# A change to a kernel

A Trainium2 kernel in raw Bass. Each change is traced through the code before it is run; then its result is given, and at the end why.

## The inputs

From the reference program:

~~~python
D_MODEL = 1024
BATCH = 1
SEQ = 1024
DEPTH = 1
D_MIX = 2 * D_MODEL
D_A = D_MIX // 2
D_B = D_MIX - D_A
A_GROUPS = 8
A_GROUP_DIM = D_A // A_GROUPS
A_CHUNK = 128
B_HEADS = 4
B_DK = D_B // 2 // B_HEADS
B_DV = D_B // B_HEADS
B_GATE_RANK = 16
B_GATE_TAU = 16.0
B_CHUNK = 64
D_IN = 3 * D_A + 2 * B_HEADS * B_DK + 2 * D_B + B_GATE_RANK
EPS = 1e-6
_first_inputs = first_inputs
_narrow_inputs = first_inputs
D_PLE = 256
M_HEADS = 4
M_HEAD_DIM = 128
M_WIDTH = M_HEADS * M_HEAD_DIM
M_CONV = 5
M_CHUNK = 64
N_GATE = 4 * M_HEADS
A_HEADS = 8
A_KV_HEADS = 2
A_HEAD_DIM = 64
A_WIDTH = A_HEADS * A_HEAD_DIM
A_KV_WIDTH = A_KV_HEADS * A_HEAD_DIM
A_GROUP = A_HEADS // A_KV_HEADS
WINDOW = 128
A_BLOCK = 128
MIX_WIDTH = M_WIDTH + A_WIDTH
IN_WIDTH = 4 * M_WIDTH + N_GATE + A_WIDTH + 2 * A_KV_WIDTH
D_FF = ((-(-8 * D_MODEL // 3) + 255) // 256) * 256
ALPHA = (2 * DEPTH) ** 0.25
BETA = (8 * DEPTH) ** -0.25
LN_EPS = 1e-5
MH_EPS = 1e-6
_first_inputs_2 = second_inputs
def setup_inputs(seed=0):
    out = dict(first_inputs(seed))
    for name, value in second_inputs(seed + 1).items():
        if name != "x":
            out[name + "_2"] = value
    for name, value in third_inputs(seed + 2).items():
        if name != "x":
            out[name + "_3"] = value
    return out
def setup_inputs(seed=0):
    import zlib
    import numpy as np
    out = dict(_drawn_inputs(seed))
    spreads = {}
    factors = {}
    for name, (base, spread) in spreads.items():
        noise = np.random.default_rng([zlib.crc32(name.encode()), seed]).standard_normal(out[name].shape)
        drawn = base * np.exp(spread * noise) if base else spread * noise
        out[name] = __import__('jax').numpy.asarray(drawn.astype(out[name].dtype))
    for name, factor in factors.items():
        out[name] = (out[name] * factor).astype(out[name].dtype)
    return out
~~~

## The kernel

This version passes the check below. Parts that the changes do not touch are left out, as marked.

~~~python
import math
from contextlib import ExitStack
import concourse.bass as bass
from concourse import mybir
P = 128
S = 1024
HALF = 512
DT = 8
F32 = mybir.dt.float32
F32R = mybir.dt.float32r
ACT = mybir.ActivationFunctionType
ALU = mybir.AluOpType
# ... lines 13 to 15 left out
GATE_ROWS = 36
TAPS = 5
PAD = TAPS // 2
BIG = 1.0e30
LINE = 256
PLACES = {}
class Phase:
# ... lines 23 to 34 left out
    def sb(self, name, shape, dt=F32):
        if self.side == "left" and 4 * math.prod(shape[1:]) % LINE == 0:
            gap = -((self.nc.sbuf_base + 31) // 32 * 32) % LINE
            if gap:
                self.stack.enter_context(self.nc.sbuf_tensor(f"{self.name}_{name}_gap", [P, gap // 4], F32, side=self.side))
# ... lines 40 to 43 left out
    def ps(self, name, shape, dt=F32):
        return self.stack.enter_context(self.nc.psum_tensor(f"{self.name}_{name}", shape, dt))
# ... lines 46 to 85 left out
def split_low(nc, ve, blocks, rounded, split_done, done=0):
# ... lines 87 to 390 left out
    return Stage(w, DT, rhs, NB, act=copy, dve=convolve, late=silu, pads=PAD)
def copy_stage(nc, w, rhs, NB, dst, func=ACT.Copy):
    return Stage(w, DT, rhs, NB, act=lambda n, acc, tmp: nc.scalar.activation(dst[:, n, :], acc[:], func))
# ... lines 394 to 408 left out
    def __init__(self, ph, name, pair, weights, takes, plan, slots=2, lead=8.0, ahead=None, fetched=False, after=None, opens=None, steps=False):
        self.opens, self.stepped = opens, ph.sem(f"{name}_stepped") if steps else None
        self.nc, self.pair, self.weights, self.takes, self.plan, self.slots, self.lead = ph.nc, pair, weights, takes, plan, slots, lead
# ... lines 412 to 496 left out
    def __init__(self, ph, name, feed, taps_of, bias_of, out_of, before=None, slots=2):
        self.nc, self.feed, self.taps_of, self.bias_of, self.out_of, self.before, self.slots = ph.nc, feed, taps_of, bias_of, out_of, before, slots
# ... lines 499 to 567 left out
M_H, M_DH = 4, 128
# ... lines 569 to 571 left out
class RowNorm:
    STEP, SQUARES = 0.62, 6
# ... lines 574 to 578 left out
        self.sums, self.free, self.second_at, self.halves = sums, free, second_at, halves
# ... lines 580 to 599 left out
        tile, before = self.sums
# ... lines 601 to 729 left out
    def __init__(self, nc, ph, consts, bank, inside, x, pair, block_sum, g, b, first=None):
# ... lines 731 to 735 left out
        self.first, self.weights_at, self.wait = first, 12.6, self.split.wait
# ... lines 737 to 758 left out
        self.nc, self.bank, self.w, self.source, self.base, self.pair = nc, bank, w, source, base, pair
# ... lines 760 to 887 left out
        self.nc, self.plan, self.sources, self.slots, self.begin, self.step = nc, plan, sources, slots, begin, step
# ... lines 889 to 959 left out
        self.nc, self.plan, self.weights = nc, plan, weights
# ... lines 961 to 974 left out
class FastLeadInputs:
# ... lines 976 to 990 left out
    def bias(self, o, k):
# ... lines 992 to 1000 left out
    def rounding(self, o, se):
        for k in range(FAST_ROWS):
# ... lines 1003 to 1009 left out
            bias = self.bias(o, k)
# ... lines 1011 to 1017 left out
    def lowering(self, o, ve):
        for k in range(FAST_ROWS):
# ... lines 1020 to 1030 left out
            bias, high = self.bias(o, k), self.inputs.high[o][:, k]
# ... lines 1032 to 1121 left out
        self.nc, self.plan, self.inputs, self.weights, self.hidden, self.space = nc, plan, inputs, weights, hidden, space
# ... lines 1123 to 1201 left out
    bank = [space[:, i * HALF:(i + 1) * HALF] for i in range(8)]
# ... lines 1203 to 1208 left out
    def __init__(self, nc, ph, name, tiles, sources, out, stored, begin, step, each, before=4.5, free=None):
        self.nc, self.tiles, self.sources, self.out, self.stored, self.free = nc, tiles, sources, out, stored, free
        self.begin, self.step, self.each, self.before = begin, step, each, before
# ... lines 1212 to 1334 left out
        self.nc, self.plan, self.source, self.slots, self.begin, self.step = nc, plan, source, slots, begin, step
# ... lines 1336 to 1417 left out
    def __init__(self, nc, ph, plan, inputs, weights, space, tail=0):
        self.nc, self.plan, self.inputs, self.weights, self.space, self.tail = nc, plan, inputs, weights, space, tail
# ... lines 1420 to 1450 left out
class GatedWeights(FastWeights):
# ... lines 1452 to 1454 left out
        self.quarter = quarter
# ... lines 1456 to 1461 left out
    def loads(self, sp):
# ... lines 1463 to 1471 left out
        for n in range(self.plan.ups, len(self.plan.order)):
# ... lines 1473 to 1479 left out
            sp.dma_start(tile, self.quarter(sp, *self.plan.order[n])).then_inc(self.tile_landed[i], 16)
# ... lines 1481 to 1503 left out
        for n, (at, opens, steps, halves, out, width, ready) in enumerate(self.jobs):
# ... lines 1505 to 1511 left out
        for n, (at, opens, steps, halves, out, width, ready) in enumerate(self.jobs):
# ... lines 1513 to 1522 left out
        for n, (at, opens, steps, halves, out, width, ready) in enumerate(self.jobs):
# ... lines 1524 to 1532 left out
GLA_H, GLA_DV, GLA_C = 4, 256, 64
# ... lines 1534 to 1552 left out
def first_head(nc, d, consts, const_loads, cols, x, h, pair, logits, ahead, after):
    RING, TILE, R = 6, 5.6, 16
    v = x
    with Phase(nc, "b1_head") as ph:
# ... lines 1557 to 1562 left out
        bank = [ph.ps(f"bank{i}", [P, HALF]) for i in range(8)]
# ... lines 1564 to 1585 left out
        with nc.Block() as block:
# ... lines 1587 to 1654 left out
            def _(se):
# ... lines 1656 to 1669 left out
                def softening():
                    for n, i, u, c in units:
# ... lines 1672 to 1675 left out
                        nc.scalar.activation(soft[:, n, c], total[u % 2][:], ACT.Abs, bias=ba[:, n:n + 1]).then_inc(magnitude, 1)
                    for n in range(GLA_H):
                        yield soft_at + 2.0 * n
                        se.wait_ge(magnitude, 2 * n + 2)
                        nc.scalar.activation(soft[:, n, :], soft[:, n, :], ACT.Exp, scale=-1.0).then_inc(exp_done, 1)
                    for n in range(GLA_H):
                        yield soft_at + 10.0 + 2.0 * n
                        se.wait_ge(exp_done, n + 1)
                        nc.scalar.activation(soft[:, n, :], soft[:, n, :], ACT.Ln, bias=1.0).then_inc(soft_ready, 1)
# ... lines 1685 to 1692 left out
            def _(ve):
# ... lines 1694 to 1698 left out
                def constants():
                    yield -5.0
                    nc.vector.memset(resets[:], 1.0)
                    ve.drain()
# ... lines 1703 to 1725 left out
class LinearAttention:
    HALFS, UNITS, SPAN = 2 * GLA_H, 4 * GLA_H, 22.0
    def __init__(self, nc, ph, consts, cols, logits, v, qk, feed, heads_at, blocks_of):
        self.nc, self.logits, self.v, self.qk, self.feed, self.heads_at, self.blocks_of = nc, logits, v, qk, feed, heads_at, blocks_of
        self.ident, self.le, self.bg = consts["ident"], consts["le"], cols["b_norm_g"]
        def slots(name, shape, n=2):
# ... lines 1732 to 1738 left out
        self.turned, self.sc, self.kv, self.ot = (ph.ps(name, [P, HALF]) for name in ("turned", "sc", "kv", "ot"))
# ... lines 1740 to 1742 left out
        self.kv_ready, self.state_done, self.o_ready = (ph.sem("gla_kv_ready"), ph.sem("gla_state_done"), ph.sem("gla_o_ready"))
# ... lines 1744 to 1755 left out
    def arguments(self, ve):
        for u in range(self.HALFS):
# ... lines 1758 to 1763 left out
            self.nc.vector.tensor_tensor(self.chunks(kd[:]), b4[:, :, P - 1:P].broadcast_to([P, 4, P]), b4, ALU.subtract).then_inc(self.arg_set, 1)
            yield self.at(u) - 11.3
            self.nc.vector.tensor_tensor(qe[:].rearrange("p (n c) -> p n c", c=GLA_C), b2,
                                         b2[:, :, GLA_C // 2 - 1:GLA_C // 2].broadcast_to([P, 8, GLA_C]), ALU.subtract).then_inc(self.arg_set, 1)
# ... lines 1768 to 1772 left out
    def exponentials(self, se):
        for u in range(self.HALFS):
            i = u % 2
            b = self.logits[:, u // 2, self.span(u)]
            for m, (dst, src, scale, args) in enumerate(((self.kd[i], self.kd[i][:], 1.0, 1), (self.ke[i], self.qe[i][:], -1.0, 2),
                                                         (self.qe[i], self.qe[i][:], 1.0, 2), (self.ex[i], self.ex[i][:], 1.0, 4),
                                                         (self.qb[i], b, 1.0, 4))):
                yield self.at(u) - 11.0 + 0.7 * m
                se.wait_ge(self.arg_set, 4 * u + args)
                self.nc.scalar.activation(dst[:], src, ACT.Exp, scale=scale / 16.0).then_inc(self.exped, 1)
            yield self.at(u) - 7.5
            self.nc.scalar.activation(self.decay[i][:], self.chunks(b)[:, :, P - 1], ACT.Exp, scale=1.0 / 16.0).then_inc(self.exped, 1)
# ... lines 1785 to 1833 left out
    def products(self, pe):
        for w in range(self.UNITS):
            u, h, i = w // 2, w // 4, (w // 2) % 2
            for p in self.updates(w):
                yield self.unit_at(w) + 0.45 * (p % 2)
                if p % 2 == 0:
                    pe.wait_ge(self.kdt_ready, u + 1)
                    if w:
                        pe.wait_ge(self.state_done, self.made(w))
# ... lines 1843 to 1845 left out
            for p in (2 * (w % 4), 2 * (w % 4) + 1):
# ... lines 1847 to 1854 left out
                if p:
                    pe.wait_ge(self.state_done, 7 * h + p)
# ... lines 1857 to 1863 left out
    def states(self, ve):
        for w in range(self.UNITS):
            h = w // 4
            for p in self.updates(w):
# ... lines 1868 to 1872 left out
                n, kv = 7 * h + p, self.kv[:, (p % 2) * GLA_DV:(p % 2 + 1) * GLA_DV]
                if p == 0:
                    self.nc.vector.tensor_copy(self.state[n % 3][:], kv).then_inc(self.state_done, 1)
                else:
                    ve.wait_ge(self.state_done, n)
                    ve.wait_ge(self.exped, 6 * (w // 2) + 6)
                    self.nc.vector.scalar_tensor_tensor(out=self.state[n % 3][:], in0=self.state[(n - 1) % 3][:],
                                                        scalar=self.decay[(w // 2) % 2][:, p % 4:p % 4 + 1], in1=kv,
                                                        op0=ALU.mult, op1=ALU.add).then_inc(self.state_done, 1)
    def sizes(self, se):
        for w in range(self.UNITS):
# ... lines 1884 to 1891 left out
            se.drain()
            self.nc.scalar.activation(self.ss[w % 2][:], self.ss[w % 2][:], ACT.Sqrt, bias=1e-6).then_inc(self.std_ready, 1)
# ... lines 1894 to 1941 left out
        weights = [d["w_bgate"][n] if kind == "g" else d["w_qk"][n + (GLA_H if kind == "k" else 0)] for kind, n in order]
# ... lines 1943 to 1968 left out
def spatial_gates(nc, d, consts, cols, pair, qk, out, ahead, after):
    RING, TILE, G, T = 8, 5.6, 8, 4
    with Phase(nc, "sgu") as ph:
# ... lines 1972 to 2012 left out
        with nc.Block() as block:
            @block.sync
            def _(sp):
# ... lines 2016 to 2028 left out
                def small():
                    yield 1.0
                    sp.dma_start(ws[:].rearrange("p g t -> p (g t)"), d["w_sT"]).then_inc(ws_landed, 16)
                    sp.dma_start(shift[:].rearrange("p g t -> p (g t)"), d["b_s"].broadcast_to([P, G * P])).then_inc(bs_landed, 16)
# ... lines 2033 to 2080 left out
            def _(se):
# ... lines 2082 to 2100 left out
                def roots():
                    for j in range(2):
                        yield norm_at[j] + 2.0
                        se.wait_ge(mv_ready, T * j + T)
                        nc.scalar.activation(rstd[:, T * j:T * j + T], mv[:, T * j:T * j + T, 1], ACT.Sqrt, bias=1e-6).then_inc(std_ready, 1)
# ... lines 2106 to 2199 left out
def seven_out(nc, d, consts, first, second, y, high_over, low_over, ahead):
# ... lines 2201 to 2217 left out
    with Phase(nc, "b1_out") as ph:
# ... lines 2219 to 2233 left out
        def quarter(p, i, j):
# ... lines 2235 to 2247 left out
        with nc.Block() as block:
# ... lines 2249 to 2278 left out
            def _(se):
# ... lines 2280 to 2299 left out
                def copies(o, place, done):
                    for p in range(FAST_ROWS):
                        yield plan.end(p, o) + 0.1
                        ready(se, p, o)
                        nc.scalar.activation(quarter(p, *place), bank(p, o), ACT.Copy).then_inc(done, 1)
# ... lines 2305 to 2307 left out
            def _(ve):
# ... lines 2309 to 2327 left out
                def after(count):
# ... lines 2329 to 2346 left out
                def joining():
                    for p in range(FAST_ROWS):
# ... lines 2349 to 2352 left out
                        nc.vector.tensor_tensor(middle, middle, y[:, 2 * p + 1:2 * p + 2, right].broadcast_to([P, 2, HALF]), ALU.add).then_inc(joined, 1)
                at = plan.pass_at(1) + 7.0
                weave(weights(), operands(), difference("T3", at, "B22", "B12", ALU.subtract, split(2)), difference("T1", at + 13.5, "B12", "B11", ALU.subtract, after(0)),
                      difference("T2", at + 27.0, "T3", "B11", ALU.add, after(1)), difference("T4", at + 40.5, "B21", "T2", ALU.subtract, after(2)),
# ... lines 2357 to 2360 left out
def head_stage(nc, name, consts, x, y, pair, norm_of, w_gates, ga, gb, w_v, v_take, rows_of, ahead, after, rows_late=15.0):
    R, NV = GATE_ROWS, HALF
    with Phase(nc, name) as ph:
        raw = ahead.raw
        wh, wl = ph.sb("wh", [P, DT, NV], F32R), ph.sb("wl", [P, DT, NV], F32R)
        bank = [ph.ps(f"bank{i}", [P, HALF]) for i in range(8)]
# ... lines 2367 to 2387 left out
        with nc.Block() as block:
            @block.sync
            def _(sp):
                def weights():
# ... lines 2392 to 2398 left out
                    for i in range(2):
                        yield w_at + 2.0 * DT + 3.0 + 2.0 * i
                        sp.wait_ge(w_low, DT - 1 + i)
                        ahead.fetch(sp, i, after[i])
# ... lines 2403 to 2443 left out
            def _(se):
# ... lines 2445 to 2449 left out
                def gates():
# ... lines 2451 to 2456 left out
                    se.drain().then_inc(gates_done, 1)
# ... lines 2458 to 2474 left out
def mlstm_rows(nc, ph, tiles, gi, gf, cols, consts, dram, col_out, turned, gates_done):
# ... lines 2476 to 2479 left out
    before = ph.sb("before", [R, NCH])
# ... lines 2481 to 2484 left out
    args_ready = ph.sem("args_ready")
# ... lines 2486 to 2492 left out
    def soften(se):
        se.wait_ge(gates_done, 1)
        nc.scalar.activation(soft[:], gf[:], ACT.Abs, bias=bf[0:R, :])
        se.drain()
        nc.scalar.activation(soft[:], soft[:], ACT.Exp, scale=-1.0)
        se.drain()
        nc.scalar.activation(soft[:], soft[:], ACT.Ln, bias=1.0).then_inc(soft_ready, 1)
    def exponentials(se):
        se.wait_ge(args_ready, 1)
        for i in (1, 2):
            nc.scalar.activation(quant[i][:], quant[i][:], ACT.Exp)
        nc.scalar.activation(quant[3][:], m[:], ACT.Exp, scale=-1.0)
        nc.scalar.activation(decay[:], decay[:], ACT.Exp)
        se.drain().then_inc(exps_done, 1)
# ... lines 2507 to 2510 left out
    def arguments(ve):
# ... lines 2512 to 2519 left out
        ve.drain()
        ve.wait_ge(soft_ready, 1)
        nc.vector.tensor_tensor(lf[:], lf[:], soft[:], ALU.subtract)
        ve.drain()
# ... lines 2524 to 2527 left out
        ve.drain()
# ... lines 2529 to 2537 left out
        ve.drain()
        nc.vector.tensor_tensor(ends[:, 2, :], ends[:, 0, :], ends[:, 1, :], ALU.subtract)
        ve.drain()
        nc.vector.tensor_tensor(decay[:], ends[:, 2, :], before[:], ALU.add)
        nc.vector.tensor_tensor(chunks(quant[1][:]), chunks(rel[:]), before[:, :, None].broadcast_to([R, NCH, P]), ALU.add)
        nc.vector.tensor_tensor(chunks(quant[2][:]), chunks(quant[0][:]), ends[:, 2, :, None].broadcast_to([R, NCH, P]), ALU.add)
        ve.drain().then_inc(args_ready, 1)
# ... lines 2545 to 2557 left out
    return Aside((soften, exponentials, columns_out), arguments, turn, store)
class HalfHeads:
    def __init__(self, nc, ph, consts, dram, gate_cols, qk, first_weights):
        self.nc, self.dram, self.gate_cols, self.qk = nc, dram, gate_cols, qk
        self.masks = (consts["m_mask_f"], consts["m_mask_b"])
        self.weights = [first_weights[:].rearrange("p (a c) -> p a c", a=2)]
        self.queries = [ph.sb("queries0", [P, 2, HALF])]
        self.landed = [ph.sem(f"rows_landed{i}") for i in range(3)]
        self.args_ready, self.exp_ready, self.queries_ready = ph.sem("args_ready"), ph.sem("weights_ready"), ph.sem("queries_ready")
# ... lines 2567 to 2570 left out
    def load(self, sp, n):
        h, i = n // 2, n % 2
        for dr in range(2):
            row, c = slice(32 * dr + h, 32 * dr + h + 1), slice((i ^ dr) * HALF, ((i ^ dr) + 1) * HALF)
            sp.dma_start(self.weights[n % 3][:, dr, :], self.dram["m_rel"][row, c].broadcast_to([P, HALF])).then_inc(self.landed[n % 3], 16)
            sp.dma_start(self.queries[n % 3][:, dr, :], self.dram["m_inter"][row, c].broadcast_to([P, HALF])).then_inc(self.landed[n % 3], 16)
    def weigh(self, pool, n):
        nc, h, i = self.nc, n // 2, n % 2
        pool.wait_ge(self.landed[n % 3], 64 * (n // 3) + 64)
        slots = [self.weights[n % 3][:, dr, :].rearrange("p (n c) -> p n c", c=P) for dr in range(2)]
        for dr in range(2):
            c0 = (i ^ dr) * DT // 2
            nc.gpsimd.tensor_tensor(slots[dr], slots[dr], self.gate_cols[:, 0, c0:c0 + DT // 2, 32 * dr + h:32 * dr + h + 1].broadcast_to(
                [P, DT // 2, P]), ALU.add)
        pool.drain()
        for dr in range(2):
            nc.gpsimd.tensor_tensor(slots[dr], slots[dr], self.masks[dr][:, None, :].broadcast_to([P, DT // 2, P]),
                                    ALU.add).then_inc(self.args_ready, 1)
        for dr in range(2):
            c0 = (i ^ dr) * HALF
            nc.gpsimd.tensor_tensor(self.queries[n % 3][:, dr, :], self.queries[n % 3][:, dr, :], self.qk[:, h, c0:c0 + HALF],
                                    ALU.mult).then_inc(self.queries_ready, 1)
    def exponentials(self, se, n):
        se.wait_ge(self.args_ready, 2 * n + 2)
        self.nc.scalar.activation(self.weights[n % 3], self.weights[n % 3], ACT.Exp).then_inc(self.exp_ready, 1)
def mlstm(nc, d, consts, cols, dram, pair, qk, v, gate_cols, halves, ahead, after):
    STEP = 3.5
    HEAD = DT * STEP
    W = M_DH + 1
    UNITS = M_H * DT
    steps = [(h, k) for h in range(M_H) for k in range(DT)]
    with Phase(nc, "mlstm") as ph:
        halves.more(ph)
        decay = ph.sb("decay", [P, 2, 2, DT])
        kt = ph.sb("kt", [P, 2, DT, P])
        vw = ph.sb("vw", [P, 2, 2, M_DH + 2])
# ... lines 2607 to 2614 left out
        kv = ph.ps("kv", [P, HALF])
# ... lines 2616 to 2623 left out
        state_done = [ph.sem(f"state_done{i}") for i in range(2)]
# ... lines 2625 to 2629 left out
        weights = [d["w_mo"][h] for h in range(M_H)]
        plan = [((h + 0.6) * HEAD, 0.85 * HEAD) for h in range(M_H)]
        takes = [None] * M_H
        feed = Feed(ph, "feed", pair, weights, takes, plan, slots=1, ahead=ahead, fetched=True, after=after)
# ... lines 2634 to 2644 left out
        def chunk_of(k, dr):
            return k if dr == 0 else DT - 1 - k
        def gate_col(q, chunk, dr, h):
            return gate_cols[:, q, chunk, 32 * dr + h:32 * dr + h + 1]
        def tokens(c):
            return slice(c * P, (c + 1) * P)
        def in_slot(k, dr):
            c = chunk_of(k, dr) % (DT // 2)
            return slice(c * P, (c + 1) * P)
        def kept(h):
            return h * (DT - 1)
        with nc.Block() as block:
            @block.sync
            def _(sp):
                def rows():
                    for n in range(1, 2 * M_H):
                        yield (n - 2) * HEAD / 2 + 5.0
                        if n >= 3:
                            for dr in range(2):
                                sp.wait_ge(out_ready[dr], (n - 2) * DT // 2)
                        halves.load(sp, n)
                def decays():
                    for h in range(M_H):
                        yield (h - 1) * HEAD - 2.0
                        if h >= 2:
                            for dr in range(2):
                                sp.wait_ge(state_done[dr], kept(h - 1))
                        for dr in range(2):
                            row = slice(32 * dr + h, 32 * dr + h + 1)
                            sp.dma_start(decay[:, h % 2, dr, :], dram["m_decay"][row, :].broadcast_to([P, DT])).then_inc(decay_landed[h % 2], 16)
# ... lines 2675 to 2680 left out
            def _(pe):
                def turning_keys():
                    for h in range(M_H):
                        for half in range(2):
                            yield (h - 0.55 + 0.2 * half) * HEAD
# ... lines 2686 to 2693 left out
                def scores():
                    for w, (h, k) in enumerate(steps):
                        for dr in range(2):
# ... lines 2697 to 2699 left out
                            c = tokens(chunk_of(k, dr))
                            nc.tensor.matmul(sc[dr][:, 0:P], qk[:, M_H + h, c], qk[:, h, c], start=True, stop=True).then_inc(sc_ready[dr], 1)
                def adding():
                    for w, (h, k) in enumerate(steps):
                        for dr in range(2):
                            if k == DT - 1:
                                continue
                            m = kept(h) + k
                            yield (w + 0.5 * dr + 0.3) * STEP
                            if k == 0 and dr == 0:
                                pe.wait_ge(kt_ready, 2 * h + 2)
                            pe.wait_ge(vw_ready[dr], m + 1)
                            if dr:
                                pe.wait_ge(state_done[0], m + 1)
                            elif m:
                                pe.wait_ge(state_done[1], m)
                            nc.tensor.matmul(kv[:, 0:W], kt[:, h % 2, chunk_of(k, dr), :], vw[:, dr, m % 2, 0:W],
                                             start=True, stop=True).then_inc(kv_ready[dr], 1)
                def reading():
                    for w, (h, k) in enumerate(steps):
                        for dr in range(2):
                            yield (w + 0.5 * dr + 1.5) * STEP
                            c = chunk_of(k, dr)
                            if w:
                                pe.wait_ge(num_ready[dr], w)
                            if k:
                                if k % 4 == 0 or k == 1:
                                    pe.wait_ge(halves.queries_ready, 2 * (2 * h + k // 4) + 2)
                                pe.wait_ge(state_done[dr], kept(h) + k)
                                nc.tensor.matmul(out[dr][:, 0:W], halves.queries[(2 * h + k // 4) % 3][:, dr, in_slot(k, dr)], state[:, dr, w % 3, 0:W],
                                                 start=True, stop=False)
                            pe.wait_ge(probs_ready[dr], w + 1)
                            nc.tensor.matmul(out[dr][:, 0:W], probs[:, dr, w % 2, :], v[:, c, h, 0:W],
                                             start=(k == 0), stop=True).then_inc(out_ready[dr], 1)
                def turning_out():
                    for h in range(M_H):
                        for half in range(2):
                            yield (h + 1) * HEAD + 29.5 + 2.0 * half
# ... lines 2738 to 2747 left out
            def _(se):
                def keeping_keys():
                    for h in range(M_H):
                        for half in range(2):
                            yield (h - 0.5 + 0.2 * half) * HEAD
                            se.wait_ge(kt_turned, 2 * h + half + 1)
                            nc.scalar.activation(kt[:, h % 2, 4 * half:4 * half + 4, :].rearrange("p t c -> p (t c)"), turned[:], ACT.Copy,
                                                 scale=M_DH ** -0.5).then_inc(kt_ready, 1)
                def exponentials():
                    for n in range(1, 2 * M_H):
                        yield (n - 1) * HEAD / 2 + (3.0 if n > 1 else 11.5)
                        halves.exponentials(se, n)
                def weighing():
                    for w, (h, k) in enumerate(steps):
                        for dr in range(2):
                            if k == DT - 1:
                                continue
                            m = kept(h) + k
                            yield (w + 0.5 * dr - 0.5) * STEP
                            if m >= 2:
                                se.wait_ge(kv_ready[dr], m - 1)
                            c = chunk_of(k, dr)
                            nc.scalar.activation(vw[:, dr, m % 2, 0:W], v[:, c, h, 0:W], ACT.Copy,
                                                 scale=gate_col(2, c, dr, h)).then_inc(vw_ready[dr], 1)
                def reading():
                    for w, (h, k) in enumerate(steps):
                        for dr in range(2):
# ... lines 2775 to 2778 left out
                            nc.scalar.activation(num[:, h % 2, dr, chunk_of(k, dr), 0:W], out[dr][:, 0:W], ACT.Copy).then_inc(num_ready[dr], 1)
                def deviations():
                    for h in range(M_H):
                        yield (h + 1) * HEAD + 24.5
                        se.wait_ge(mv_ready, h + 1)
                        nc.scalar.activation(rstd[:], mv[:, :, 1], ACT.Sqrt, bias=1e-6).then_inc(std_ready, 1)
                weave(feed.high(se), feed.taking(se), keeping_keys(), exponentials(), weighing(), reading(), deviations())
            @block.vector
            def _(ve):
                def weights():
                    for w, (h, k) in enumerate(steps):
                        for dr in range(2):
                            yield (w + 0.5 * dr + 0.6) * STEP
                            n = 2 * h + k // 4
                            if k % 4 == 0:
                                ve.wait_ge(halves.exp_ready, n + 1)
                            if w >= 2:
                                ve.wait_ge(out_ready[dr], w - 1)
                            ve.wait_ge(sc_ready[dr], w + 1)
                            nc.vector.scalar_tensor_tensor(out=probs[:, dr, w % 2, :], in0=sc[dr][:, 0:P], scalar=M_DH ** -0.5,
                                                           in1=halves.weights[n % 3][:, dr, in_slot(k, dr)],
                                                           op0=ALU.mult, op1=ALU.mult).then_inc(probs_ready[dr], 1)
                def states():
                    for w, (h, k) in enumerate(steps):
                        for dr in range(2):
# ... lines 2804 to 2806 left out
                            yield (w + 0.5 * dr + 0.65) * STEP
                            ve.wait_ge(kv_ready[dr], m + 1)
                            if w >= 2:
                                ve.wait_ge(out_ready[dr], w - 1)
                            after = state[:, dr, (w + 1) % 3, 0:W]
                            if k == 0:
                                if dr == 0:
                                    ve.wait_ge(decay_landed[h % 2], 32 * (h // 2) + 32)
                                nc.vector.tensor_copy(after, kv[:, 0:W]).then_inc(state_done[dr], 1)
                            else:
                                ve.wait_ge(state_done[dr], m)
                                c = chunk_of(k, dr)
                                nc.vector.scalar_tensor_tensor(out=after, in0=state[:, dr, w % 3, 0:W], scalar=decay[:, h % 2, dr, c:c + 1],
                                                               in1=kv[:, 0:W], op0=ALU.mult, op1=ALU.add).then_inc(state_done[dr], 1)
                def finishing():
                    for h in range(M_H):
                        at = (h + 1) * HEAD
                        body = num[:, h % 2, :, :, 0:M_DH]
                        hsum = body[:, 0]
                        yield at + 2.2 * STEP
                        for dr in range(2):
                            ve.wait_ge(num_ready[dr], DT * (h + 1))
                        last_col = num[:, h % 2, :, :, M_DH]
                        nc.vector.scalar_tensor_tensor(out=den[:], in0=last_col, scalar=-1.0, in1=last_col, op0=ALU.mult, op1=ALU.max)
                        ve.drain()
                        for dr in range(2):
                            nc.vector.tensor_tensor(den[:, dr, :], den[:, dr, :], gate_cols[:, 3, :, 32 * dr + h], ALU.max)
                        ve.drain()
# ... lines 2835 to 2854 left out
                        ve.drain()
# ... lines 2856 to 2861 left out
                        ve.drain()
# ... lines 2863 to 2878 left out
def window_attention(nc, d, consts, cols, pair, v, qk, aq, halves, ahead, after):
# ... lines 2880 to 2885 left out
    with Phase(nc, "gqa") as ph:
        ak, av_rows = ph.sb("ak", [P, S]), ph.sb("av_rows", [P, S])
        av = ph.sb("av", [P, DT, P])
        bias = ph.sb("bias", [P, 2, 2, 3 * P])
# ... lines 2890 to 2902 left out
        exp_ready = [ph.sem(f"exp_ready{j}") for j in range(2)]
# ... lines 2904 to 2910 left out
        weights, takes, convs = [], [], []
# ... lines 2912 to 2917 left out
        feed = Feed(ph, "feed", pair, weights, takes, plan, ahead=ahead, fetched=True, after=after)
# ... lines 2919 to 2922 left out
        for i, kind in enumerate(kinds):
            if kind == "c":
                takes[i] = conv.keep(i, convs.index(i))
            elif kind in "kv":
# ... lines 2927 to 2936 left out
        with nc.Block() as block:
            @block.sync
            def _(sp):
                def biases():
                    yield -5.0
                    sp.dma_start(sink[:], d["a_sink"].broadcast_to([P, 8])).then_inc(sink_landed, 16)
                    for b in range(HEADS):
# ... lines 2944 to 2947 left out
                        sp.dma_start(bias[:, b % 2, :, :].rearrange("p j c -> p (j c)"), d["a_bias"][b]).then_inc(bias_landed[b % 2], 16)
# ... lines 2949 to 3008 left out
            def _(ve):
                def minima():
                    for w, (b, n) in enumerate(units):
                        for j in range(2):
# ... lines 3013 to 3015 left out
                            if w == 0 and j == 0:
                                ve.wait_ge(sink_landed, 16)
                                nc.vector.tensor_scalar(sink[:], sink[:], -1.0, None, ALU.mult)
                                ve.drain()
                            if w >= 2:
                                ve.wait_ge(exp_ready[j], w - 1)
# ... lines 3022 to 3027 left out
                            nc.vector.tensor_tensor_reduce(s[:, w % 2, j, first:3 * P], sc[j][:, 0:wide], bias[:, b % 2, j, near:near + wide],
                                                           1.0, head, ALU.add, ALU.min, least[:, w % 2, j:j + 1]).then_inc(least_ready[j], 1)
                def scaling():
                    for w, (b, n) in enumerate(units):
                        yield begin + w * SPACE + 4.0
                        for j in range(2):
                            ve.wait_ge(exp_ready[j], w + 1)
# ... lines 3035 to 3043 left out
            def _(se):
# ... lines 3045 to 3050 left out
                def exponentials():
                    for w, (b, n) in enumerate(units):
                        for j in range(2):
                            yield begin + w * SPACE + 2.4 + 0.7 * j
                            first = window(n)[3]
                            se.wait_ge(least_ready[j], w + 1)
                            if w >= 2:
                                se.wait_ge(turned_ready[j], w - 1)
                            nc.scalar.activation(e[:, w % 2, j, first:], s[:, w % 2, j, first:], ACT.Exp, scale=-1.0,
                                                 bias=least[:, w % 2, j:j + 1], accum_out=total[:, w % 2, j:j + 1]).then_inc(exp_ready[j], 1)
# ... lines 3061 to 3067 left out
                                se.wait_ge(o_ready, w)
                            nc.scalar.activation(et[:, j, 0:(hi - lo) * P], turned[j][:, 0:(hi - lo) * P], ACT.Copy).then_inc(et_ready[j], 1)
                def gathered():
                    for w, (b, n) in enumerate(units):
                        yield begin + w * SPACE + 12.5
                        se.wait_ge(o_ready, w + 1)
                        nc.scalar.activation(aq[:, b, n * P:(n + 1) * P], o[:, 0:P], ACT.Copy).then_inc(o_taken, 1)
                def weights_ahead():
                    yield begin + 24 * SPACE
                    halves.exponentials(se, 0)
                weave(feed.high(se), feed.taking(se), conv.smoothing(se), place_values(), exponentials(), placing(), gathered(), weights_ahead())
def second_feed_forward(nc, name, d, cols, consts, x, base, block_sum):
    GATES, KTS = DT // 2, FFN_CUTS2
    PAIRS = GATES + sum(KTS)
    plan = GatedPlan(PAIRS, KTS, {0: 22.0, 4: 45.0})
    CHUNKS, ends = len(KTS), [sum(KTS[:c + 1]) for c in range(len(KTS))]
    sources = [(d["w_pleg"][2 * s], d["w_pleg"][2 * s + 1]) for s in range(GATES)]
    sources += [(d["w_ffn"][2 * j], d["w_ffn"][2 * j + 1]) for j in range(PAIRS - GATES)]
    quarters = nc.dram_tensor(f"{name}_quarters", (FAST_ROWS * CHUNKS, P, 4, HALF), F32, kind="Internal").ap()
# ... lines 3087 to 3091 left out
    with Phase(nc, name) as ph:
# ... lines 3093 to 3105 left out
        weights = GatedWeights(nc, ph, plan, sources, quarter_of, 5, 12.2, 0.66)
# ... lines 3107 to 3111 left out
        norm, table_loads, bank, inside = fast_lead(nc, ph, inputs, space, consts, x, block_sum, g, (14.5, 23.0))
# ... lines 3113 to 3150 left out
        def quarter(p, q):
# ... lines 3152 to 3164 left out
        with nc.Block() as block:
# ... lines 3166 to 3187 left out
            def _(pool):
                def block_sums(half, first, second):
                    for n, (q, o, p) in enumerate([(q, o, p) for q, o in (first, second) for p in range(FAST_ROWS)]):
# ... lines 3191 to 3194 left out
                        if n:
                            nc.gpsimd.tensor_tensor(block_sum[:, half], quarter(0, first[0]) if n == 1 else block_sum[:, half], quarter(p, q),
# ... lines 3197 to 3205 left out
            def _(se):
# ... lines 3207 to 3220 left out
                def scaling():
                    for i, (n, c, h, at) in enumerate(rests):
# ... lines 3223 to 3226 left out
                        nc.scalar.activation(rest[:], rest[:], ACT.Identity, scale=ALPHA, bias=offsets[:, n:n + 1]).then_inc(rest_scaled, 1)
# ... lines 3228 to 3240 left out
            def _(ve):
# ... lines 3242 to 3312 left out
                def adding():
                    for s, o in plan.order[plan.ups:]:
# ... lines 3315 to 3317 left out
                        c11, c12, c21, c22 = (quarter(p, q) for q in ("C11", "C12", "C21", "C22"))
# ... lines 3319 to 3364 left out
def second_block(nc, d, consts, cols, x, y, block_sum, carry):
# ... lines 3366 to 3368 left out
    with ExitStack():
        with Phase(nc, "b2m") as ph:
            pair = Pair(ph, "x", DT, within=x)
            v = ph.sb("v", [P, DT, M_H, M_DH + 2])
            gate_cols = ph.sb("gate_cols", [P, 4, DT, GATE_ROWS])
# ... lines 3374 to 3426 left out
def second_arrays(a):
# ... lines 3428 to 3437 left out
    bias = np.where(rel[None] <= 128, slopes[:, None, None] * rel[None], BIG).astype(np.float32)
    bias = np.stack([bias[0:4], bias[4:8]], axis=2)
# ... lines 3440 to 3467 left out
def normalise_heads(nc, name, x, first, NB, picks, spreads, var_scale, scale_of):
    NH = 8
    with Phase(nc, name) as ph:
# ... lines 3471 to 3480 left out
        with nc.Block() as block:
# ... lines 3482 to 3486 left out
            def _(se):
# ... lines 3488 to 3492 left out
                nc.scalar.activation(rows[:], total[:], ACT.Sqrt, scale=var_scale, bias=1e-6).then_inc(std_ready, 1)
# ... lines 3494 to 3519 left out
def delta_rows(nc, ph, tiles, ga, gb, cols, consts, dram, col_out, turned, gates_done, tables_stored):
# ... lines 3521 to 3526 left out
    args_ready, exps_done = ph.sem("args_ready"), ph.sem("exps_done")
# ... lines 3528 to 3532 left out
    def soften(se):
        se.wait_ge(gates_done, 1)
        nc.scalar.activation(soft[:], ga[:], ACT.Abs, bias=cols["g_dt"][0:R, :])
        nc.scalar.activation(rate[:], cols["g_alog"][0:R, :], ACT.Exp).then_inc(rate_ready, 1)
        se.drain()
        nc.scalar.activation(soft[:], soft[:], ACT.Exp, scale=-1.0)
        se.drain()
        nc.scalar.activation(soft[:], soft[:], ACT.Ln, bias=1.0).then_inc(soft_ready, 1)
        nc.scalar.activation(quant[1][:], gb[:], ACT.Sigmoid)
    def exponentials(se):
        se.wait_ge(args_ready, 1)
        nc.scalar.activation(quant[2][:], quant[0][:], ACT.Exp)
        nc.scalar.activation(quant[3][:], quant[3][:], ACT.Exp)
        nc.scalar.activation(ends[:], ends[:], ACT.Exp)
        se.drain().then_inc(exps_done, 1)
# ... lines 3548 to 3552 left out
    def arguments(ve):
# ... lines 3554 to 3559 left out
        ve.drain()
        ve.wait_ge(soft_ready, 1)
        nc.vector.tensor_tensor(g[:], g[:], soft[:], ALU.add)
        ve.drain()
        ve.wait_ge(rate_ready, 1)
        nc.vector.tensor_scalar(g[:], g[:], rate[:], -1.0, ALU.mult, ALU.mult)
        ve.drain()
        nc.vector.tensor_tensor_scan(gc[F, :], resets[F, :], g[F, :], 0.0, ALU.mult, ALU.add)
        nc.vector.tensor_tensor_scan(gc[B, ::-1], resets[B, :], g[B, ::-1], 0.0, ALU.mult, ALU.add)
        ve.drain()
        nc.vector.tensor_copy(ends[F, :], chunks(gc[:])[F, :, P - 1])
        nc.vector.tensor_copy(ends[B, :], chunks(gc[:])[B, :, 0])
        ve.drain()
        nc.vector.tensor_tensor(chunks(quant[3][:]), ends[:, :, None].broadcast_to([R, NCH, P]), chunks(gc[:]),
                                ALU.subtract)
        ve.drain().then_inc(args_ready, 1)
# ... lines 3576 to 3603 left out
        self.kt = tile("kt", [P, DT, P], self.places["kt0"])
# ... lines 3605 to 3614 left out
        self.nc, self.weights, self.x, self.source, self.ahead, self.banks, self.free = nc, weights, x, source, ahead, banks, free
# ... lines 3616 to 3698 left out
def delta_rule(nc, d, consts, cols, dram, gate_cols, mix, rest, nq, block_sum, ahead, first):
    HEAD, STEP, LEVEL = 56.0, 3.5, 6.0
    NG, H, INNER = 4, P // 2, LEVELS - 1
    halves = (slice(0, H), slice(H, P))
    with Phase(nc, "delta") as ph:
# ... lines 3704 to 3722 left out
        qs, ks, vs, kt, pt, full = [first.qs, qs1], [first.ks, ks1], [first.vs, vs1], [first.kt, kt1], [first.pt, pt1], [full0, full1]
# ... lines 3724 to 3752 left out
        KS, W, SU = range(3)
# ... lines 3754 to 3762 left out
        def chunk_of(k, dr):
            return k if dr == 0 else DT - 1 - k
# ... lines 3765 to 3785 left out
        with nc.Block() as block:
            @block.sync
            def _(sp):
                def loads():
                    def gate_row(h, dr):
                        row = 32 * dr + h
                        sp.dma_start(pt[h % 2][:, dr].rearrange("p t c -> p (t c)"),
                                     dram["g_gc"][row:row + 1, :].broadcast_to([P, S])).then_inc(row_landed[h % 2][dr], 16)
# ... lines 3794 to 3798 left out
                    for dr in range(2):
                        sp.dma_start(end_row[:, dr].rearrange("p h t -> p (h t)"), dram["g_end"][32 * dr:32 * dr + G_H, :].rearrange(
                            "(o h) t -> o (h t)", o=1).broadcast_to([P, G_H * DT])).then_inc(end_landed[dr], 16)
# ... lines 3802 to 3829 left out
            def _(pool):
# ... lines 3831 to 3868 left out
                def finishing():
                    for h in range(G_H):
# ... lines 3871 to 3878 left out
                        nc.gpsimd.tensor_tensor(osum[:], osum[:], ss[:, :, None].broadcast_to([P, DT, P]), ALU.mult).then_inc(normed, 1)
                weave(masking(), corners(), finishing(), *(blocks(h, half) for h in range(G_H) for half in range(2)))
            @block.tensor
            def _(pe):
# ... lines 3883 to 3962 left out
                def stepping(h, dr):
                    i = h % 2
                    for k in range(DT):
# ... lines 3966 to 3987 left out
                        if k < DT - 1:
                            nc.tensor.matmul(rec_a[dr][:, SU, :], kt[i][:, ch, :], vkd[:, dr, :], start=True, stop=True).then_inc(su_ready[dr], 1)
# ... lines 3990 to 4007 left out
            def _(se):
# ... lines 4009 to 4049 left out
                def stepping(h, dr):
                    for k in range(DT):
# ... lines 4052 to 4058 left out
                        if k < DT - 1:
                            nc.scalar.activation(vkd[:, dr, :], rec_a[dr][:, W, :], ACT.Copy, scale=column(kept, ch, dr, h)).then_inc(vkd_ready[dr], 1)
                        nc.scalar.activation(vn[:, dr, :], rec_a[dr][:, W, :], ACT.Copy, scale=gate_col(1, ch, dr, h)).then_inc(vn_ready[dr], 1)
                def finishing():
                    for h in range(G_H):
                        yield finish_time(h) + 4.0
                        se.wait_ge(ss_ready, h + 1)
                        nc.scalar.activation(ss[:], ss[:], ACT.Sqrt, scale=1.0 / G_D, bias=1e-6).then_inc(rooted, 1)
# ... lines 4067 to 4069 left out
            def _(ve):
                def preparing():
# ... lines 4072 to 4076 left out
                    for dr, rows in enumerate(halves):
                        nc.vector.tensor_copy(beta_far[rows], gate_cols[rows, 1, :, 32 * dr:32 * dr + G_H]).then_inc(kept_ready, 1)
                    nc.vector.tensor_tensor(kept[:], gate_cols[:, 1], gate_cols[:, 3], ALU.mult).then_inc(kept_ready, 1)
# ... lines 4080 to 4215 left out
        self.bank = ph.ps(f"{name}_bank", [P, HALF])[:] if bank is None else bank
# ... lines 4217 to 4235 left out
        for m, (_, x, square_scale, kind, gain, wait) in enumerate(self.jobs):
# ... lines 4237 to 4242 left out
        for m, (_, x, square_scale, kind, gain, wait) in enumerate(self.jobs):
# ... lines 4244 to 4270 left out
        for m, (_, x, square_scale, kind, gain, wait) in enumerate(self.jobs):
# ... lines 4272 to 4280 left out
def neighbourhood_attention(nc, d, consts, cols, dram, pair, x, nv, nq, ahead, after, first, gate_cols):
# ... lines 4282 to 4295 left out
    weights = []
# ... lines 4297 to 4302 left out
    with Phase(nc, "na") as ph:
# ... lines 4304 to 4329 left out
        exp_ready = [ph.sem(f"exp_ready{j}") for j in range(2)]
# ... lines 4331 to 4337 left out
        def slot(m):
# ... lines 4339 to 4394 left out
        with nc.Block() as block:
# ... lines 4396 to 4581 left out
            def _(se):
                def exponentials():
                    for w, (b, pr) in enumerate(units):
                        for j in range(2):
                            yield begin + w * SPACE + 3.2 + 0.9 * j
                            se.wait_ge(least_ready[j], w + 1)
                            if w:
                                se.wait_ge(turned_ready[j], w)
                            if w >= 2:
                                se.wait_ge(e_ready[j], w - 1)
                            for i, rows in enumerate((slice(0, GRID), slice(GRID, P)) if shifted(pr) else (slice(0, P),)):
                                last = nc.scalar.activation(e_of(pr)[rows, j, i * GRID:i * GRID + WK], s[rows, j, :], ACT.Exp, scale=-1.0,
                                                            bias=least[rows, w % 2, j:j + 1], accum_out=total[rows, w % 2, j:j + 1])
                            last.then_inc(exp_ready[j], 1)
# ... lines 4596 to 4619 left out
                def growing_first():
                    for half in range(2):
                        for dr in range(2):
# ... lines 4623 to 4626 left out
                            for c in range(half * DT // 2, (half + 1) * DT // 2):
                                last = nc.scalar.activation(first.pt[:, dr, c, :], first.pt[:, dr, c, :], ACT.Exp,
                                                            bias=first.lowered[:, c, 32 * dr:32 * dr + 1])
# ... lines 4630 to 4643 left out
def third_feed_forward(nc, name, d, consts, cols, x, y, block_sum, sink):
# ... lines 4645 to 4654 left out
    with Phase(nc, name) as ph:
# ... lines 4656 to 4667 left out
        weights = SevenWeights(nc, ph, plan, source, 7, 3.6, 0.66)
# ... lines 4669 to 4672 left out
        norm, table_loads, bank, inside = fast_lead(nc, ph, inputs, space, consts, x, block_sum, g, (-0.5, 14.5), (2.0, 2.0), ((3, 3), (5, 5), (4, 4)), halves=(1,))
# ... lines 4674 to 4711 left out
        def quarter(p, q):
# ... lines 4713 to 4947 left out
    halves = [(h, n, DT * h + n) for h in range(2) for n in range(DT)]
# ... lines 4949 to 4958 left out
        bank = [space[:, i * HALF:(i + 1) * HALF] for i in range(8)]
# ... lines 4960 to 5045 left out
def third_block(nc, d, consts, cols, x, base, block_sum, carry, sink):
# ... lines 5047 to 5053 left out
    with ExitStack():
        with Phase(nc, "b3m") as ph:
            nq = ph.sb("nq", [P, 4, S])
            gate_cols = ph.sb("gate_cols", [P, 5, DT, GATE_ROWS])
# ... lines 5058 to 5218 left out
~~~

## The check

Each version is built for the chip and then run in the instruction-level simulator with its race detector on. The run must end, and the outputs must be finite and agree with the reference within bounds. A version can fail by a data race, a semaphore race, a deadlock, NaN or inf, wrong values, a read of memory that it has not written, or a refusal by the build. The simulator fills memory that was never written with NaN and refuses most reads of bytes that still belong to an earlier tile.

## Change 1, to the kernel above

~~~diff
--- before.py
+++ after.py
@@ -2653,6 +2653,8 @@
             return slice(c * P, (c + 1) * P)
         def kept(h):
             return h * (DT - 1)
+        def kv_of(dr):
+            return kv[:, dr * HALF // 2:dr * HALF // 2 + W]
         with nc.Block() as block:
             @block.sync
             def _(sp):
@@ -2709,11 +2711,9 @@
                             if k == 0 and dr == 0:
                                 pe.wait_ge(kt_ready, 2 * h + 2)
                             pe.wait_ge(vw_ready[dr], m + 1)
-                            if dr:
-                                pe.wait_ge(state_done[0], m + 1)
-                            elif m:
-                                pe.wait_ge(state_done[1], m)
-                            nc.tensor.matmul(kv[:, 0:W], kt[:, h % 2, chunk_of(k, dr), :], vw[:, dr, m % 2, 0:W],
+                            if m:
+                                pe.wait_ge(state_done[dr], m)
+                            nc.tensor.matmul(kv_of(dr), kt[:, h % 2, chunk_of(k, dr), :], vw[:, dr, m % 2, 0:W],
                                              start=True, stop=True).then_inc(kv_ready[dr], 1)
                 def reading():
                     for w, (h, k) in enumerate(steps):
@@ -2812,12 +2812,12 @@
                             if k == 0:
                                 if dr == 0:
                                     ve.wait_ge(decay_landed[h % 2], 32 * (h // 2) + 32)
-                                nc.vector.tensor_copy(after, kv[:, 0:W]).then_inc(state_done[dr], 1)
+                                nc.vector.tensor_copy(after, kv_of(dr)).then_inc(state_done[dr], 1)
                             else:
                                 ve.wait_ge(state_done[dr], m)
                                 c = chunk_of(k, dr)
                                 nc.vector.scalar_tensor_tensor(out=after, in0=state[:, dr, w % 3, 0:W], scalar=decay[:, h % 2, dr, c:c + 1],
-                                                               in1=kv[:, 0:W], op0=ALU.mult, op1=ALU.add).then_inc(state_done[dr], 1)
+                                                               in1=kv_of(dr), op0=ALU.mult, op1=ALU.add).then_inc(state_done[dr], 1)
                 def finishing():
                     for h in range(M_H):
                         at = (h + 1) * HEAD
~~~

### Trace

**Step 1. The diff in order.**
- Hunk 1 adds `kv_of(dr)`, a slice of the PSUM tile `kv`: `kv[:, dr * HALF // 2:dr * HALF // 2 + W]`.
- Hunk 2, in the TensorE `adding`: the cross-direction waits (`state_done[0]` at `m + 1` for dr 1, `state_done[1]` at `m` for dr 0) become one same-direction wait, `state_done[dr]` at `m` when `m` is nonzero. The output moves from `kv[:, 0:W]` to `kv_of(dr)`.
- Hunk 3, in the VectorE `states`: both reads of `kv[:, 0:W]`, the copy at k = 0 and the `in1` of the fused multiply-add, become `kv_of(dr)`.
- No allocation, shape of `state`, or increment changes.

**Step 2. Are the new slices legal and in bounds?**
`HALF` is 512 and `W = M_DH + 1` is 129. For dr 0 the slice is columns 0 to 129; for dr 1, `1 * 512 // 2` = 256, so columns 256 to 385. In bytes these are 0 to 516 and 1024 to 1540 of a 2048-byte row.
`kv = ph.ps("kv", [P, HALF])` is 512 fp32, exactly one bank, so both slices are inside it and disjoint. Starts are 4-byte aligned. TensorE writes fp32 to PSUM; VectorE takes one PSUM tensor, with `state` in SBUF and `decay` as a pointer scalar. The operands are legal. Both directions still share one physical bank, all four quadrants.

**Step 3. Is each slice written before its first read?**
PE writes `kv_of(dr)` and increments `kv_ready[dr]`. VectorE runs `ve.wait_ge(kv_ready[dr], m + 1)` before reading `kv_of(dr)`. At h = 0, k = 0 both directions have m = 0, and the read waits for 1. Writer and reader name the same slice, so there is no unwritten read.

**Step 4. Does `start=True` in one half damage the other half?**
The Trainium skill's page on PSUM says a first matmul clears the `has_written` bits over the whole bank in the quadrants written, and leaves data alone. Each product here is a single matmul with `start=True, stop=True`, so no partial sum is open in the other half. Values survive.

**Step 5. Is a half protected against its own next write?**
Direction 0: m = 1 waits `state_done[0]` at 1, which the VectorE copy for m = 0 posts. A middle trip, h = 2, k = 3, has m = 17 and waits for 17, posted by the update for m = 16. The last, h = 3, k = 6, has m = 27 and waits for 27. At a head boundary, h = 1, k = 0, m = 7 waits for 7, after k = 6 of head 0. The same holds for direction 1. Within a half, byte reuse is ordered.

**Step 6. What do the removed waits leave between the two halves?**
Before, `pe.wait_ge(state_done[0], m + 1)` kept the dr 1 write behind VectorE's dr 0 read, and `pe.wait_ge(state_done[1], m)` kept the next dr 0 write behind the dr 1 read. Both pass through one bank, and now neither is present.

First trip, w = 0, h = 0, k = 0. PE runs the dr 0 matmul at 0.3 STEP and posts `kv_ready[0]` = 1. VectorE then may run `tensor_copy(after, kv_of(0))`, placed at 0.65 STEP. PE's dr 1 matmul, placed at 0.8 STEP, waits only for `vw_ready[1]` at 1, as `m` is 0. ScalarE posts that from `weighing`, with no wait on VectorE's copy: its guard `se.wait_ge(kv_ready[dr], m - 1)` starts at m = 2. So the TensorE write of columns 256 to 385 may overlap the VectorE read of columns 0 to 129.

Does the weave order help? The times fix the order of issue on one queue, not the order between PE and VectorE. Only semaphores do that.

**Step 7. Does some other PE wait supply the order by another route?**
Take w = 3, h = 0, m = 3. The dr 1 matmul needs VectorE's dr 0 update for m = 3, that is `state_done[0]` = 4.
- PE `reading` falling between the two matmuls is that of step 2, dr 0, at (2 + 1.5) STEP = 3.5 STEP. It waits `state_done[0]` at `kept(h) + k` = 2, which is two too low, and `probs_ready[0]` at 3, which is VectorE's weighting of step 2.
- `reading` of step 3 dr 0, at 4.5 STEP, comes after the matmul at 3.8 STEP; even it waits only for 3.
- `num_ready` comes from ScalarE after `out_ready`, hence from earlier PE work.
- `vw_ready[1]` at 4 rests on `kv_ready[1]` at 2, a PE increment.
- `scores` has its waits at lines 2697 to 2699, which are left out. Their content is not guessed at; the verdict rests on the printed waits.

The reverse pair: dr 0 at m = 4 waits `state_done[0]` at 4. VectorE's dr 1 read for m = 3 sits after that increment in `states`, so it may still be pending when the matmul writes. `reading` of step 2 dr 1, at 4.0 STEP, waits `state_done[1]` at 2, not 4. In the last pair, m = 27 for dr 1 waits `state_done[1]` at 27 while VectorE reads dr 0 for m = 27. No printed wait closes either direction.

**Step 8. Is a shared bank with disjoint columns a fault?**
The skill's PSUM page says that a TensorE write and a VectorE read in one bank and one quadrant at once raise a collision even at disjoint columns, with wrong read data, and that guarding must go by bank and quadrant, not by address. Both operands cover all 128 partitions, so every quadrant is shared. Splitting the columns removed the byte overlap and kept the bank conflict.

**Step 9. The other users of the removed waits.**
- `vw` slots: ScalarE reuses `vw[:, dr, m % 2]` after `kv_ready[dr]` at `m - 1`, unchanged.
- `state` slots: VectorE still waits `out_ready[dr]` at `w - 1`, and PE `reading` still waits `state_done[dr]` at `kept(h) + k`.
- `decay` slots: SP waits both directions at `kept(h - 1)`, unchanged.
- `kt`: dr 1 follows the dr 0 matmul of k = 0 on PE, which waited `kt_ready`. Its reuse guard, `se.wait_ge(kt_turned, 2 * h + half + 1)` in `keeping_keys`, is unchanged.
- Deadlock: the new wait at `m` is met by the previous update of the same direction, which depends on an earlier matmul. No cycle forms.

**Step 10. Forecast.**
Values, bounds, initialisation and liveness hold. The fault met first is the unordered pair in step 6: PE writes one half of the `kv` bank while VectorE may read the other, from the first chunk onward in both directions. The forecast is a data race of the PSUM-bank kind. The remaining doubt is the left-out wait in `scores` and whether the detector judges by bank or by bytes.

Verdict before the run: it fails with a data race (chance of passing: 20 in 100).

### Result

The version failed with a data race.

~~~text
PsumBankConflict: PSUM bank conflict (core 0): DVE READ(mlstm_kv) and the earlier PE WRITE(mlstm_kv) both use PSUM bank 2, partitions 0-31, and nothing orders them: the earlier instruction is PE instruction #4774 and engine DVE is only synchronized with PE instructions through #4772.
Prior Instruction I-10941 :  PE Matmult wait:S[mlstm_vw_ready1]>=1 out=[dt.float32@mlstm_kv_set+256:[[512, 128], [1, 129]]] in=[dt.float32@mlstm_vw_set+260:[[520, 128], [1, 129]], dt.float32@mlstm_kt_set+896:[[2048, 128], [1, 128]]] start_tensor_calc=True stop_tensor_calc=True tile_size=(128, 128) tile_position=(0, 0)  update:S[mlstm_kv_ready1]++1
Current Instruction I-12163 : DVE TensorCopy wait:S[mlstm_decay_landed0]>=32 out=[dt.float32@mlstm_state_set+130:[[780, 128], [1, 129]]] in=[dt.float32@mlstm_kv_set:[[512, 128], [1, 129]]]  update:S[mlstm_state_done0]++1
~~~

## Trying a fix

Step 6 found this pair: PE's `mlstm_kv+256` write, #4774, against DVE's `mlstm_kv` TensorCopy, ordered only through #4772 in bank 2. The repair must order whole-bank turns: both products written before either read, and both reads finished before the next pair. The halves make that possible.

~~~diff
--- before.py
+++ after.py
@@ -2708,10 +2708,11 @@
                                 continue
                             m = kept(h) + k
-                            yield (w + 0.5 * dr + 0.3) * STEP
+                            yield (w + 0.1 * dr + 0.3) * STEP
                             if k == 0 and dr == 0:
                                 pe.wait_ge(kt_ready, 2 * h + 2)
                             pe.wait_ge(vw_ready[dr], m + 1)
                             if m:
-                                pe.wait_ge(state_done[dr], m)
+                                for side in range(2):
+                                    pe.wait_ge(state_done[side], m)
                             nc.tensor.matmul(kv_of(dr), kt[:, h % 2, chunk_of(k, dr), :], vw[:, dr, m % 2, 0:W],
                                              start=True, stop=True).then_inc(kv_ready[dr], 1)
@@ -2806,5 +2807,6 @@
                             m = kept(h) + k
                             yield (w + 0.5 * dr + 0.65) * STEP
-                            ve.wait_ge(kv_ready[dr], m + 1)
+                            for side in range(2):
+                                ve.wait_ge(kv_ready[side], m + 1)
                             if w >= 2:
                                 ve.wait_ge(out_ready[dr], w - 1)
~~~

VectorE reads neither half until both writes of chunk m are done, and TensorE starts chunk m + 1 only after both reads. The second product no longer waits for the first read. The new risk is a circular wait through queue order; placing the dr 1 matmul at 0.4 STEP, before the 0.65 STEP read and after ScalarE's weighing, should avoid it. Left-out waits remain a small doubt. Chance of passing: 88 in 100.

The patched version passed the check.

The run confirms that the patch cures the conflict; it was not run on a chip. "Must" overstates "both products written before either read": a read between the two writes also works if ordered. The patch gives up that order, holding dr 0's read for dr 1's product. Queue order behind dr 0's waits already makes dr 1's two `state_done` waits and its two `kv_ready` waits redundant. No run tested the 0.1 spacing alone.

## Why change 1 failed

The rule is in the message (same bank and partitions, unordered) and on the Trainium skill's PSUM page, which guards by bank and quadrant, not by address.

Before the change, `pe.wait_ge(state_done[0], m + 1)` put the dr 1 write behind the dr 0 read, and `pe.wait_ge(state_done[1], m)` put the next dr 0 write behind the dr 1 read.

A run on a chip would be harmed whenever the two overlap in time: the skill page measured error 1004 and wrong read data even at disjoint columns. This kernel was not run on a chip.

The trace in hindsight. The forecast was right, by the real cause. Step 6 decided it, naming exactly the reported pair, and step 8 supplied the bank rule.

The result settles both doubts of step 10 for the first pair: the checker judges by bank, and the left-out waits in `scores` do not order it. Step 7 judged by the printed waits alone, so for its later pairs, m = 3, 4 and 27, the left-out lines stay open: the message names only the one conflict.

The reverse pair of step 7, the next dr 0 write against the dr 1 read, is closed in the patched version by the dr 0 matmul's wait for `state_done[1]` at m. The first pair is closed from the other side: the dr 0 read waits for `kv_ready[1]` at m + 1.

To carry over. When a change splits one PSUM tile into column halves and drops the waits between their users, check whether the halves share a bank and quadrant. If they do, an access by one of TensorE, VectorE and ScalarE to one half still needs an order, by semaphore, against an access by another of them to the other half, two reads included.
